# A change to a kernel

A Trainium2 kernel in raw Bass. Each change is traced through the code before it is run; then its result is given, and at the end why.

## The inputs

From the reference program:

~~~python
D_MODEL = 1024
BATCH = 1
SEQ = 512
DEPTH = 2
DEC_BATCH = 1
DEC_SEQ = 32
PAST_LEN = 512
CHUNK = 64
N_RET_HEADS = 4
RET_DK = 128
RET_DV = 256
RET_ROPE_THETA = 10000.0
N_DIFF_HEADS = 8
DIFF_HD = 64
DIFF_ROT = DIFF_HD // 4
ROPE_THETA = 500000.0
Q_BLOCK = 128
D_FF = 2816
CONV_W = 3
EPS = 1e-6
RET_QK = N_RET_HEADS * RET_DK
RET_V = N_RET_HEADS * RET_DV
DIFF_W = N_DIFF_HEADS * 2 * DIFF_HD
SPLITS = (RET_QK, RET_QK, RET_V, RET_V, DIFF_W, DIFF_W, DIFF_W, D_MODEL, D_MODEL)
IN_W = sum(SPLITS)
kernel_name = 'hybrid_retention_diffattn_streaming_step'
_drawn_inputs = setup_inputs
def setup_inputs(seed: int = 0) -> dict:
    key = jax.random.key(seed)
    ks = jax.random.split(key, 24)
    def nrm(k, shape, scale):
        return jax.random.normal(k, shape, jnp.float32) * scale
    return {
        'x_prompt': nrm(ks[0], (BATCH, SEQ, D_MODEL), 1.0),
        'x_sample': nrm(ks[1], (DEC_BATCH, DEC_SEQ, D_MODEL), 1.0),
        'cache_k': nrm(ks[2], (DEPTH, DEC_BATCH, PAST_LEN, N_DIFF_HEADS, 2 * DIFF_HD), 1.0),
        'cache_v': nrm(ks[3], (DEPTH, DEC_BATCH, PAST_LEN, N_DIFF_HEADS, 2 * DIFF_HD), 1.0),
        'state_ret': nrm(ks[4], (DEPTH, DEC_BATCH, N_RET_HEADS, RET_DK, RET_DV), 0.5),
        'state_conv': nrm(ks[5], (DEPTH, DEC_BATCH, CONV_W - 1, 2 * D_FF), 1.0),
        'norm1_g': 1.0 + nrm(ks[6], (DEPTH, D_MODEL), 0.05),
        'w_in': nrm(ks[7], (DEPTH, D_MODEL, IN_W), D_MODEL ** -0.5),
        'ret_norm_g': 1.0 + nrm(ks[8], (DEPTH, RET_DV), 0.05),
        'q_norm_g': 1.0 + nrm(ks[9], (DEPTH, DIFF_HD), 0.05),
        'k_norm_g': 1.0 + nrm(ks[10], (DEPTH, DIFF_HD), 0.05),
        'lambda_q1': nrm(ks[11], (DEPTH, DIFF_HD), 0.1),
        'lambda_k1': nrm(ks[12], (DEPTH, DIFF_HD), 0.1),
        'lambda_q2': nrm(ks[13], (DEPTH, DIFF_HD), 0.1),
        'lambda_k2': nrm(ks[14], (DEPTH, DIFF_HD), 0.1),
        'diff_norm_g': 1.0 + nrm(ks[15], (DEPTH, 2 * DIFF_HD), 0.05),
        'w_branch_a': nrm(ks[16], (DEPTH, RET_V, D_MODEL), RET_V ** -0.5),
        'w_branch_b': nrm(ks[17], (DEPTH, DIFF_W, D_MODEL), DIFF_W ** -0.5),
        'w_out': nrm(ks[18], (DEPTH, D_MODEL, D_MODEL), D_MODEL ** -0.5),
        'norm2_g': 1.0 + nrm(ks[19], (DEPTH, D_MODEL), 0.05),
        'w_up': nrm(ks[20], (DEPTH, D_MODEL, 2 * D_FF), D_MODEL ** -0.5),
        'conv_w': nrm(ks[21], (DEPTH, CONV_W, 2 * D_FF), CONV_W ** -0.5),
        'conv_b': nrm(ks[22], (DEPTH, 2 * D_FF), 0.02),
        'w_down': nrm(ks[23], (DEPTH, D_FF, D_MODEL), D_FF ** -0.5),
    }
def setup_inputs(seed=0):
    import zlib
    import numpy as np
    out = dict(_drawn_inputs(seed))
    spreads = {}
    factors = {'conv_b': 2.787}
    for name, (base, spread) in spreads.items():
        noise = np.random.default_rng([zlib.crc32(name.encode()), seed]).standard_normal(out[name].shape)
        drawn = base * np.exp(spread * noise) if base else spread * noise
        out[name] = __import__('jax').numpy.asarray(drawn.astype(out[name].dtype))
    for name, factor in factors.items():
        out[name] = (out[name] * factor).astype(out[name].dtype)
    return out
~~~

## The kernel

This version passes the check below. Parts that the changes do not touch are left out, as marked.

~~~python
from contextlib import ExitStack, contextmanager
import numpy as np
import concourse.bass as bass
from concourse import mybir
F32 = mybir.dt.float32
F32R = mybir.dt.float32r
ALU = mybir.AluOpType
ACT = mybir.ActivationFunctionType
AX = mybir.AxisListType.X
ds = bass.ds
P = 128
DEPTH = 2
D_MODEL = 1024
SEQ = 512
DEC = 32
PAST = 512
TOK = SEQ + DEC
HALF = TOK // 2
NT = SEQ // P
TILES = NT + 1
# ... lines 21 to 28 left out
UC = 256
# ... lines 30 to 116 left out
    def at(self, sem, key=None, k=None):
        if k is None:
            k = self.known.keys[(self.phase, sem, key)] if self.known else 1
        k = max(k, self.waited.get(sem, k))
        if sem in self.pending and k > self.waited[sem]:
            self.settle()
        self.waited[sem] = k
        self.pending.add(sem)
        if self.known is None:
            return self.handles(sem), 1
        c = self.known
        if self.phase == "P":
            return self.handles(sem), k
        value = c.per.get("P", {}).get(sem, 0) + k
        if self.phase == "end":
            return self.handles(sem), value + DEPTH * c.layer(sem)
        value += c.start(self.phase).get(sem, 0)
        if c.layer(sem):
            value = self.layer * c.layer(sem) + value
        each = c.per.get(self.phase, {}).get(sem, 0)
        if self.index is not None and each:
            value = self.index * each + value
        return self.handles(sem), value
    def own(self):
        sem, k = self.last or (self.step, self.here.get(self.step, 0))
        return self.at(sem, k=k)
# ... lines 143 to 159 left out
def program(nc, A, known):
# ... lines 161 to 163 left out
    with ctx:
# ... lines 165 to 182 left out
        hl1 = sb("hl1", [P, KC, 2, TOK], F32R)
        xs = sb("xs", [P, KC, 2, DEC], F32R)
# ... lines 185 to 189 left out
        at = 0
# ... lines 191 to 222 left out
        rawq = sb("rawq", [P, TILES, UC], F32, base)
        rk = rawq
# ... lines 225 to 261 left out
            th = sb("th", [P, GP], F32, s)
            af = sb("af", [P, GP], F32, s)
            cs = sb("cs", [P, 4, 2 * FB], F32, s)
            csT = sb("csT", [2 * FB, 4, P], F32, s)
        ps = ctx.enter_context(nc.psum_tensor("ps", [P, 4096], F32))
# ... lines 267 to 272 stand in the diff
        def pv(bank, rows, n, off=0):
            return ps[0:rows, BANK[bank] + off:BANK[bank] + off + n]
        UNITS = dict(S=1, D=4, R=11, M=16, F=FB + KC, G=FB + KC)
        FIRST = dict(S=0, D=1, R=17, M=28, F=44, G=55)
        LEN = dict(S=[UNIT], D=[UNIT] * 4, R=[UNIT] * 11, M=[UNIT] * 16, F=[UNIT] * FB + [DU] * KC, G=[UNIT] * FB + [DU] * KC)
# ... lines 278 to 300 left out
        def kv_store(S, e, l, i, name, buf):
            dst = A[f"new_{name}_prompt"][ds(l, 1), 0, :, ds(i * 2, 2), :].rearrange("a (c p) h d -> p (a c) h d", p=P)
            e.dma_start(dst, buf[:, 0:NT, :].rearrange("p c (h d) -> p c h d", h=2)).then_inc(*S.up("kv_out", (name, 0), n=16))
            dst = A[f"new_{name}_sample"][ds(l, 1), 0, :, ds(i * 2, 2), :].rearrange("a s h d -> s a h d")
            e.dma_start(dst, buf[0:DEC, NT:TILES, :].rearrange("p c (h d) -> p c h d", h=2)).then_inc(
                *S.up("kv_out", (name, 4), n=16))
        def sync_program(S):
# ... lines 308 to 320 left out
            with S.layers() as l:
                for phase, _ in ORDER:
                    with S.body(phase) as i:
# ... lines 324 to 329 left out
                        if phase == "D":
                            for j, what in enumerate(us):
                                load_unit(phase, j, what)
                                if j == 1:
                                    e.wait_ge(*S.at("o_ready", k=0))
                                    e.wait_ge(*S.at("t_ready", k=0))
# ... lines 336 to 339 left out
                        elif phase == "R":
                            for j, what in enumerate(us):
                                load_unit(phase, j, what)
                                if j == 1:
                                    e.wait_ge(*S.at("pe_step", k=0))
                                    e.wait_ge(*S.at("dve_step", k=0))
                                    e.wait_ge(*S.at("act_step", k=0))
                                    e.wait_ge(*S.at("act_free_t", k=0))
                                    e.wait_ge(*S.at("dve_free_t", k=0))
                                    e.wait_ge(*S.at("dve_free_o", k=0))
# ... lines 350 to 368 left out
            e.wait_ge(*S.at("kv_out", k=0))
# ... lines 370 to 373 left out
        def pool_program(S):
# ... lines 375 to 395 left out
            with S.layers() as l:
                with S.body("S"):
                    lo("S", 1)
                    norm_power("t")
                    for s in ("act_step", "dve_step", "cs_out"):
                        e.wait_ge(*S.at(s, k=0))
                    S.settle()
                    e.memset(rawq[:, NT, :], 0.0).then_inc(*S.up("pool_step", "zeroed"))
# ... lines 404 to 438 left out
        def pe_program(S):
# ... lines 440 to 453 left out
            def mm_bank():
                tile[0] += 1
                return f"mm{(tile[0] - 1) % 2}"
# ... lines 457 to 467 left out
            def t_tile(j, col, half, X, act=0, dve=0, bank=None, chunk=None, last=None, first=False):
# ... lines 469 to 472 left out
                for c in range(KC):
                    w0 = c * UC + col * P
                    hi, lo = (X[:, c, v, half * HALF:(half + 1) * HALF] for v in (0, 1))
# ... lines 476 to 478 left out
                    if chunk:
                        chunk(c, half)
# ... lines 481 to 492 left out
            def spread(bank, other):
# ... lines 494 to 500 left out
                ins.then_inc(*S.up("s_ready", "spread"))
            def n_tile(j, m, X, XS, act=0, dve=0, chunk=None, bank=None):
                bank = bank or mm_bank()
                acquire(bank, act, dve)
                if m < NT:
                    out = pv(bank, P, UC)
                    for c in range(KC):
                        hi, lo = (X[:, c, v, m * P:(m + 1) * P] for v in (0, 1))
                        wh, wl = (w[:, slot(S.phase, j), c * UC:(c + 1) * UC] for w in (whi, wlo))
                        if m == 0:
                            weights(j, c)
                        if chunk:
                            chunk(c, int(m > 1))
                        e.matmul(out, hi, wh, start=(c == 0), stop=False)
                        e.matmul(out, hi, wl, start=False, stop=False)
                        ins = e.matmul(out, lo, wh, start=False, stop=(c == KC - 1))
                    ready(ins, ("N", j, m))
                else:
                    out = pv(bank, 2 * DEC, UC)
                    for c in range(KC):
                        st = XS[:, c, :, :].rearrange("p v s -> p (v s)")
# ... lines 522 to 535 stand in the diff
                acquire(bank, act, dve)
                for m in range(TILES):
                    ins = e.transpose(pv(bank, P, ROWS[m], m * P), src(m), ident[0:ROWS[m], 0:ROWS[m]])
                ins.then_inc(*S.up("s_ready", key))
            S.prime("mm_ready", 1)
            S.prime("pe_step", 1)
            S.prime("o_ready", 1)
            S.prime("t_ready", 1)
            S.prime("s_ready", 1)
            e.wait_ge(*S.at("pool_step", "one"))
            with S.layers():
                with S.body("S"):
                    start()
                    for c in range(KC):
                        weights(0, c)
                        for m in range(NT):
# ... lines 552 to 554 left out
                            hi, lo = (hl1[:, c, v, m * P:(m + 1) * P] for v in (0, 1))
# ... lines 556 to 559 left out
                            if c == KC - 1:
                                ready(ins, ("N", 0, m))
                    stats("t")
                    e.wait_ge(*S.at("xs_ready", "xs"))
                    out = pv(S_BANKS[NT], 2 * DEC, UC)
                    for c in range(KC):
                        st = xs[:, c, :, :].rearrange("p v s -> p (v s)")
                        e.matmul(out, st, whi[:, 0, c * UC:(c + 1) * UC], start=(c == 0), stop=False)
                        ins = e.matmul(out, st, wlo[:, 0, c * UC:(c + 1) * UC], start=False, stop=(c == KC - 1))
# ... lines 569 to 576 stand in the diff
                        for c in range(NT):
                            ins = e.transpose(pv("t", P, P, c * P), kc_n[:, c, :], ident)
                        ins.then_inc(*S.up("t_ready", ("kc", hh)))
                    def queries(m):
                        if m == 1:
                            e.wait_ge(*S.at("tables", k=0))
# ... lines 583 to 589 stand in the diff
                        for kind, t, c in FILL[filled[0]:filled[0] + n]:
                            u = 2 if kind == "g" else 3
                            if t == 0 and kind != "s":
                                weights(u, c)
                            if c == 0:
# ... lines 595 to 597 left out
                            if kind == "g":
                                out = pv(bank, P, HALF)
                                w0 = c * UC + (t // 2) * P
                                hi, lo = (hl1[:, c, v, (t % 2) * HALF:(t % 2 + 1) * HALF] for v in (0, 1))
# ... lines 602 to 606 left out
                            elif kind == "q":
                                out = pv(bank, P, UC)
                                hi, lo = (hl1[:, c, v, t * P:(t + 1) * P] for v in (0, 1))
# ... lines 610 to 613 left out
                                keys = [("N", 3, t)]
                            else:
                                out = pv(bank, 2 * DEC, UC)
                                st = xs[:, c, :, :].rearrange("p v s -> p (v s)")
                                e.matmul(out, st, whi[:, s, c * UC:(c + 1) * UC], start=(c == 0), stop=False)
                                ins = e.matmul(out, st, wlo[:, s, c * UC:(c + 1) * UC], start=False, stop=(c == KC - 1))
                                keys = [("N", 3, NT), ("end", 3)]
# ... lines 621 to 629 left out
                    def scores(n):
# ... lines 631 to 644 left out
                        else:
                            acquire(bank, act=1)
                            e.wait_ge(*S.at("act_free_t", ("kc", hh)))
# ... lines 648 to 651 left out
                        ins.then_inc(*S.up("s_ready", ("s", n)))
                    def weighted(n):
                        hh, ib = steps[n]
                        e.wait_ge(*S.at("dve_step", ("a", n)))
                        if ib < NT:
# ... lines 657 to 659 left out
                            ins.then_inc(*S.up("t_ready", ("a", n)))
                        else:
# ... lines 662 to 665 left out
                                                  prob[0:2 * DEC, n % 2, c * P:c * P + ROWS[c]], ident[0:2 * DEC, 0:2 * DEC])
                            ins.then_inc(*S.up("t_ready", ("a", n)))
                    def values(n):
                        hh, ib = steps[n]
                        acquire("o", act=1)
# ... lines 671 to 678 stand in the diff
                        else:
                            e.wait_ge(*S.at("dve_free_t", ("aT", n)))
                            e.wait_ge(*S.at("dve_free_o", ("rest", "v")))
                            e.wait_ge(*S.at(f"cache_v{hh}", "in"))
                            for c in range(TILES):
# ... lines 684 to 686 left out
                        ins.then_inc(*S.up("o_ready", (hh, ib)))
# ... lines 688 to 702 left out
                with S.body("R"):
                    start()
                    tile[0] = 0
                    for hh in range(RET_HEADS):
                        u = 3 * hh - 1
                        if hh:
                            n_unit(u, hl1, xs)
                        n_unit(u + 1, hl1, xs)
# ... lines 711 to 713 left out
                        def rscores(jb):
# ... lines 715 to 722 left out
                            e.matmul(pv(bank, P, n, (jb % 2) * 512), krT[:, jb * P:(jb + 1) * P], qrT[:, jb * P:SEQ],
                                              start=True, stop=True).then_inc(*S.up("s_ready", ("ret", hh, jb)))
                        def outs(ib):
# ... lines 726 to 731 left out
                            ins.then_inc(*S.up(("t_ready", "o_ready")[ib % 2], ("o", hh, ib)))
                        j = u + 2
                        n_tile(j, 0, hl1, xs, dve=1, act=1)
                        rscores(0)
                        rscores(1)
                        n_tile(j, 1, hl1, xs, dve=1, act=1)
                        rscores(2)
                        rscores(3)
                        n_tile(j, 2, hl1, xs, dve=1, act=1)
# ... lines 741 to 744 left out
                        e.matmul(pv("s0", DEC, DEC), krT[:, SEQ:TOK], qrT[:, SEQ:TOK], start=True, stop=True).then_inc(
                            *S.up("s_ready", ("rets", hh)))
                        n_tile(j, 3, hl1, xs, dve=1, act=1)
                        outs(2)
                        outs(3)
                        n_tile(j, 4, hl1, xs, act=1, dve=2)
# ... lines 751 to 755 left out
                        e.matmul(pv("t", DEC, RET_DV), qx[:, :], sin[:, :], start=False, stop=True).then_inc(
                            *S.up("t_ready", ("os", hh)))
# ... lines 758 to 761 left out
                        ins.then_inc(*S.up("o_ready", ("sfin", hh)))
                        acquire("s1", dve=1)
                        e.matmul(pv("s1", P, RET_DV), kz[0:DEC, NT, :], vr[0:DEC, NT, :], start=True, stop=True).then_inc(
                            *S.up("s_ready", ("snew", hh)))
                with S.body("M"):
                    start()
                    tile[0] = 0
                    def t_unit(j, X, act=0, dve=0, before=None, chunk=None):
                        for t in range(4):
                            if before:
                                before(t)
                            t_tile(j, t // 2, t % 2, X, act, dve, bank=M_BANKS[t], chunk=chunk, first=(t == 0))
                    def ret_chunk(c):
                        if c == 0:
                            e.wait_ge(*S.at("act_step", k=0))
                        feature_transposes(lambda m: oret[0:ROWS[m], c, m, :], f"s{c % 2}", ("ret", c), 1, 1)
                    spread("s0", "s0b")
                    for j in range(4):
                        t_unit(j, hl1, dve=1, before=(lambda t, j=j: ret_chunk(4 * (j - 2) + t)) if j >= 2 else None)
# ... lines 781 to 791 left out
                    for u in range(4):
                        t_unit(4 + u, hl2, dve=1, before=lambda t, u=u: dif_chunk(2 * u + t // 2) if t % 2 else None,
                               chunk=ret_ready if u == 0 else None)
# ... lines 795 to 801 left out
                    for u in range(4):
                        t_unit(8 + u, hl1, dve=1, chunk=dif_ready if u == 0 else None)
# ... lines 804 to 810 left out
                def feed_forward(phase):
                    start()
                    for j in range(FB):
                        for t in range(4):
                            t_tile(j, 1 - t // 2, t % 2, hl1, dve=1 + t % 2, bank=UP_BANKS[j % 2][t], last=(t == 3), first=(t == 0),
                                   chunk=half_ready if phase == "F" and j == 0 and t < 2 else None)
# ... lines 817 to 820 left out
                    def conv_rows():
                        acquire("o", dve=1)
                        e.wait_ge(*S.at("act_step", ("cs", FB - 1)))
                        for q in range(4):
                            ins = e.transpose(pv("o", 2 * FB, P, q * P), cs[:, q, :], ident)
                        ins.then_inc(*S.up("o_ready", "cs"))
# ... lines 827 to 872 left out
        def act_program(S):
# ... lines 874 to 892 left out
            def rest_copy(bank, key, prev, scaled=True):
                e.wait_ge(*S.at("mm_ready", key))
                e.wait_ge(*(S.at(*prev) if prev else S.at("dve_step", k=0)))
                e.wait_ge(*S.own())
                src = ps[DEC:2 * DEC, BANK[bank]:BANK[bank] + UC]
                e.activation(rest[:, :], src, ACT.Copy, scale=rs1[DEC:2 * DEC, NT:TILES] if scaled else 1.0).then_inc(
                    *S.up(f"act_free_{bank}", ("rest",) + key))
            def norm_hi(c, part, g):
                h = span(part)
                S.settle()
                e.activation(hl1[:, c, 0, h], x[:, c, h], ACT.Copy, scale=g).then_inc(*S.up("h_hi", ("hi", c, part)))
# ... lines 904 to 914 left out
            def sample_copies():
                e.wait_ge(*S.at("h_lo", k=0))
                e.wait_ge(*S.at("h_hi", k=0))
                e.activation(xs[:, :, :, :].rearrange("p c v s -> p (c v) s"),
                             hl1[:, :, :, SEQ:TOK].rearrange("p c v s -> p (c v) s"), ACT.Copy).then_inc(*S.up("xs_ready", "xs"))
            for b in BANK:
                S.prime(f"act_free_{b}", 1)
            S.prime("act_step", 1)
            for s in ("kv_out", "st_out0", "st_out1", "cs_out"):
# ... lines 924 to 932 left out
            e.activation(hr[:, 0:1], one[:, :], ACT.Square).then_inc(*S.up("act_step"))
# ... lines 934 to 943 left out
            e.activation(aT[:, 0, 0:2 * DEPTH], aT[:, 0, 8:8 + 2 * DEPTH], ACT.Exp).then_inc(*S.up("act_step", key="lexp"))
            with S.layers() as l:
                with S.body("S"):
# ... lines 947 to 950 left out
                    for m in range(NT):
                        e.wait_ge(*S.at("mm_ready", ("N", 0, m)))
                        e.activation(rawq[:, m, :], pv(S_BANKS[m], P, UC), ACT.Copy, scale=rs1[:, m:m + 1]).then_inc(
                            *S.up(f"act_free_{S_BANKS[m]}", ("q", m)))
                    rest_copy(S_BANKS[NT], ("N", 0, NT), None)
                with S.body("D") as p:
                    def square(buf, name):
                        e.wait_ge(*S.own())
# ... lines 959 to 971 stand in the diff
                            if m < NT:
                                e.wait_ge(*S.at("mm_ready", ("N", u, m)))
                                e.activation(buf[:, m, :], pv(bank, P, UC), ACT.Copy, scale=rs1[:, m:m + 1]).then_inc(
                                    *S.up(f"act_free_{bank}", (name, m)))
                            else:
                                rest_copy(bank, ("N", u, m), prev)
                                prev = (f"dve_free_{bank}", ("rest", name))
                            if u == 0 and m == 0:
                                square(rawq, "q")
                            if u == 1 and m == 0:
                                e.wait_ge(*S.at("dve_free_o", ("rest", "k")))
                                e.wait_ge(*S.at("dve_step", ("ss", "q")))
                                square(rawk, "k")
                            if u == 1 and m == 1:
                                hi("D", 2, 0)
                                hi("D", 2, 1)
                            if u == 1 and m == 2:
                                e.wait_ge(*S.at("pool_step", k=0))
                                for hh in range(2):
                                    e.wait_ge(*S.at("s_ready", ("q", hh)))
                                    e.activation(qdT[:, hh, :], pv(f"s{hh}", P, TOK), ACT.Copy,
                                                 scale=DIFF_HD ** -0.5).then_inc(*S.up(f"act_free_s{hh}", ("q", hh)))
                    e.wait_ge(*S.at("t_ready", ("kc", 0)))
                    e.activation(kcT[:, :], pv("t", P, PAST), ACT.Copy).then_inc(*S.up("act_free_t", ("kc", 0)))
                    cache_load(S, e, l, p, 1, "k")
                    def take_filled(n):
                        for kind, tt in filled_at(n):
                            if (kind, tt) == ("g", 1):
# ... lines 1000 to 1006 stand in the diff
                                e.activation(mer[:, ds(p * 2 + tt // 2, 1), (tt % 2) * HALF:(tt % 2 + 1) * HALF].rearrange("p a b -> p (a b)"),
                                             pv(bank, P, HALF), ACT.Copy).then_inc(*S.up(f"act_free_{bank}", ("ga", tt)))
                                if tt == 3:
# ... lines 1010 to 1023 stand in the diff
                        b = n % 2
                        e.wait_ge(*S.at("dve_step", ("max", n)))
                        if n >= 2:
                            e.wait_ge(*S.at("t_ready", ("a", n - 2)))
                        e.wait_ge(*S.own())
                        if ib < NT:
                            k = (ib + 1) * P
                            for c in range(2):
# ... lines 1032 to 1034 left out
                                if c == 0:
                                    i.then_inc(*S.up("act_step"))
# ... lines 1037 to 1042 left out
                    def turn(n):
                        hh, ib = steps[n]
                        e.wait_ge(*S.at("t_ready", ("a", n)))
                        if n >= 2:
                            e.wait_ge(*S.at("o_ready", steps[n - 2]))
                        e.wait_ge(*S.own())
                        if ib < NT:
                            e.activation(aT[:, n % 2, 0:(ib + 1) * P], pv("t", P, (ib + 1) * P), ACT.Copy).then_inc(
                                *S.up("act_free_t", ("aT", n)))
                        else:
                            v = pv("t", P, TILES * 2 * DEC).rearrange("p (c n) -> p c n", c=TILES)
                            e.activation(aTt[:, 0:NT, :], v[:, 0:NT, DEC:2 * DEC], ACT.Copy).then_inc(*S.up("act_free_t"))
                            e.activation(aTt[0:DEC, NT, :], v[0:DEC, NT, DEC:2 * DEC], ACT.Copy).then_inc(
                                *S.up("act_free_t", ("aTt", n)))
                    def out(n):
                        hh, ib = steps[n]
                        r = ROWS[ib]
                        e.wait_ge(*S.at("o_ready", (hh, ib)))
# ... lines 1061 to 1066 left out
                    for hh in range(2):
                        e.wait_ge(*S.at("s_ready", ("k", hh)))
# ... lines 1069 to 1074 left out
                    e.wait_ge(*S.at("dve_free_o", ("rest", "v")))
                    e.wait_ge(*S.own())
                    kv_store(S, e, l, p, "v", vd)
                    for n in range(10):
                        if n == 6:
                            e.wait_ge(*S.at("t_ready", ("kc", 1)))
                            e.wait_ge(*S.own())
                            e.activation(kcT[:, :], pv("t", P, PAST), ACT.Copy).then_inc(*S.up("act_free_t", ("kc", 1)))
# ... lines 1083 to 1088 left out
                        if n == 5:
                            e.wait_ge(*S.at("o_ready", (0, NT)))
# ... lines 1091 to 1093 left out
                with S.body("R"):
                    prev = None
                    t = 0
                    for s in ("dve_step", "s_ready", "o_ready", "t_ready", "dve_free_t", "dve_free_o", "dve_free_s0", "dve_free_s1", "dve_free_mm0",
                              "dve_free_mm1", "kv_out"):
                        e.wait_ge(*S.at(s, k=0))
                    def scale_ret(hh, m):
# ... lines 1101 to 1103 left out
                        e.activation(v, v, ACT.Copy, scale=rsr[0:r, m:m + 1]).then_inc(
                            *S.up("act_step", key=("oret", hh) if m == NT else None))
                    for hh in range(RET_HEADS):
                        for u, buf in ((0, rk), (1, vr), (2, gs)):
                            if hh == 0 and u == 0:
                                continue
                            for m in range(TILES):
                                bank = f"mm{t % 2}"
                                t += 1
                                j = 3 * hh + u - 1
                                if m == 0 and hh and u == 0:
                                    e.wait_ge(*S.at("dve_step", ("kz", hh - 1)))
                                    e.wait_ge(*S.at("s_ready", ("qk", hh - 1, 1)))
                                if m == 0 and hh and u == 1:
                                    e.wait_ge(*S.at("s_ready", ("snew", hh - 1)))
                                if m == 0 and hh and u == 2:
                                    e.wait_ge(*S.at("dve_free_t", ("os", hh - 1)))
                                    e.wait_ge(*S.at("dve_free_o", ("o", hh - 1, 3)))
# ... lines 1122 to 1125 left out
                                if m < NT:
                                    e.wait_ge(*S.at("mm_ready", ("N", j, m)))
# ... lines 1128 to 1134 left out
                                else:
                                    rest_copy(bank, ("N", j, m), prev, scaled=u < 2)
                                    prev = (f"dve_free_{bank}", ("rest", hh, u))
                                    if u == 2:
                                        e.wait_ge(*S.at(f"dve_free_{bank}", ("gsum", hh)))
                                        e.wait_ge(*S.own())
                                        e.activation(gs[0:DEC, NT, :], rest[:, 0:UC], ACT.Tanh, scale=hr[0:DEC, NT:TILES]).then_inc(
                                            *S.up("act_step", key=("gs", hh)))
# ... lines 1143 to 1149 left out
                            if u == 1:
                                for v, dst in ((0, qrT), (1, krT)):
                                    e.wait_ge(*S.at("s_ready", ("qk", hh, v)))
# ... lines 1153 to 1156 left out
                        e.wait_ge(*S.at("o_ready", ("sfin", hh)))
# ... lines 1158 to 1170 left out
                with S.body("M"):
                    for j in range(16):
                        kind = j // 4
                        if kind == 0:
                            for tt in range(4):
# ... lines 1176 to 1181 left out
                                if j >= 2:
                                    c = 4 * (j - 2) + tt
                                    g = column(l, RET_G + c % 2)
                                    e.wait_ge(*S.at("s_ready", ("ret", c)))
# ... lines 1186 to 1196 left out
                                if tt % 2:
                                    c = 2 * j + tt // 2
                                    e.wait_ge(*S.at(f"dve_free_{M_BANKS[tt]}", ("gb", j, tt)))
                                    e.wait_ge(*S.own())
                                    e.activation(tb[:, c, :], tb[:, c, :], ACT.Tanh).then_inc(*S.up("act_step", key=("gb", c)))
                                    e.wait_ge(*S.at("dve_step", ("ga", c)))
                                    e.wait_ge(*S.own())
                                    e.activation(mer[:, c, :], mer[:, c, :], ACT.Tanh).then_inc(*S.up("act_step", key=("ga", c)))
                        elif kind == 1:
# ... lines 1206 to 1208 left out
                            for c in (2 * u, 2 * u + 1):
                                e.wait_ge(*S.at("s_ready", ("dif", c)))
# ... lines 1211 to 1214 left out
                                e.activation(hl1[:, c, 0, :], pv(f"s{c % 2}", P, TOK), ACT.Copy, scale=gd[:, ds(l, 1)]).then_inc(
                                    *S.up(f"act_free_s{c % 2}", ("dif", c)))
                        elif kind == 2:
                            u = j - 8
                            for tt in range(4):
# ... lines 1220 to 1223 left out
                                e.wait_ge(*S.at("dve_step", ("mer", j, tt)))
# ... lines 1225 to 1242 left out
                def feed_forward(phase):
# ... lines 1244 to 1256 left out
                    def half_tanh(j):
                        e.wait_ge(*S.at("dve_step", ("taps", j, 1)))
                        e.wait_ge(*S.own())
                        e.activation(th[:, :], ca[:, 1, :], ACT.Tanh, scale=0.5).then_inc(*S.up("act_step", key=("th", j)))
                    def gated_hi(j):
                        e.wait_ge(*S.at("dve_step", ("af", j)))
                        e.wait_ge(*S.own())
                        e.activation(act[:, j, 0, :], af[:, :], ACT.Copy).then_inc(*S.up("act_step", key=("ahi", j)))
                    def last_rows(j):
                        for q in range(2):
                            c0 = SEQ if q == 0 else TOK + 2
                            e.wait_ge(*S.own())
                            e.activation(cs[:, 2 * q:2 * q + 2, :].rearrange("p t (s c) -> p s t c", s=2)[:, :, :, j],
                                         up[:, j % 2, :, c0:c0 + 2], ACT.Copy).then_inc(*S.up("act_step", key=("cs", j) if q else None))
# ... lines 1271 to 1306 left out
                    for u in range(1, KC):
# ... lines 1308 to 1311 left out
                        if u == 2:
                            e.wait_ge(*S.at("dve_free_o", "cs"))
# ... lines 1314 to 1337 left out
        def dve_program(S):
# ... lines 1339 to 1350 left out
            def spread_copy(bank, scale):
                e.wait_ge(*S.at("s_ready", "spread"))
# ... lines 1353 to 1392 left out
                e.tensor_tensor(v[:, 0:2, :], v[:, 0:2, :], v[:, 2:4, :], ALU.mult).then_inc(*S.up("dve_step"))
# ... lines 1394 to 1396 left out
            e.wait_ge(*S.at("act_step", "lexp"))
# ... lines 1398 to 1404 left out
                e.tensor_tensor(lam[:, l:l + 1], lam[:, l:l + 1], lamc[:, l:l + 1], ALU.subtract).then_inc(*S.up("dve_step"))
# ... lines 1406 to 1408 left out
                e.tensor_copy(sgn[DEC:2 * DEC, l:l + 1], lam[0:DEC, l:l + 1]).then_inc(*S.up("dve_step"))
            for l in range(DEPTH):
                e.wait_ge(*S.own())
                e.tensor_tensor(gd[:, l:l + 1], vecs[:, l, 18:19], lamc[:, 2 + l:3 + l], ALU.mult).then_inc(*S.up("dve_step"))
            with S.layers() as l:
                def sample_sum(buf, bank, key, *name):
                    e.wait_ge(*S.at(f"act_free_{bank}", ("rest",) + key))
                    e.wait_ge(*S.own())
                    e.scalar_tensor_tensor(out=buf, in0=pv(bank, DEC, UC), scalar=rs1[0:DEC, NT:TILES], in1=rest[:, 0:UC],
                                           op0=ALU.mult, op1=ALU.add).then_inc(*S.up(f"dve_free_{bank}", ("rest",) + name))
                with S.body("S"):
                    norm_mean("t")
                    e.wait_ge(*S.at("pool_step", "zeroed"))
                    sample_sum(rawq[0:DEC, NT, :], S_BANKS[NT], ("N", 0, NT), "q")
                    e.wait_ge(*S.at("rs_ready", "rstd"))
                    e.tensor_scalar(hr[:, :], rs1[:, :], 0.5, None, ALU.mult).then_inc(*S.up("dve_step"))
                with S.body("D") as p:
                    lreg = l
                    e.wait_ge(*S.at("pool_step", k=0))
                    def qk_sums(name):
                        e.wait_ge(*S.at("act_step", ("sq", name)))
# ... lines 1430 to 1449 left out
                        e.tensor_tensor(t1, x2, s, ALU.mult).then_inc(*S.up("dve_step"))
                        e.wait_ge(*S.own())
                        e.tensor_tensor(t2, x1, s, ALU.mult).then_inc(*S.up("dve_step"))
                        e.wait_ge(*S.own())
                        e.tensor_tensor(x1, x1, c, ALU.mult).then_inc(*S.up("dve_step"))
                        e.wait_ge(*S.own())
                        e.tensor_tensor(x2, x2, c, ALU.mult).then_inc(*S.up("dve_step"))
                        e.wait_ge(*S.own())
                        e.tensor_tensor(x1, x1, t1, ALU.subtract).then_inc(*S.up("dve_step"))
                        e.wait_ge(*S.own())
                        e.tensor_tensor(x2, x2, t2, ALU.add).then_inc(*S.up("dve_step", key=("rope", name)))
                    qk_sums("q")
                    qk_apply(rawq, "q", 0, lambda: sample_sum(rawk[0:DEC, NT, :], "o", ("N", 0, 4), "k"))
                    qk_sums("k")
                    qk_apply(rawk, "k", 1)
                    sample_sum(vd[0:DEC, NT, :], "o", ("N", 1, 4), "v")
# ... lines 1466 to 1468 left out
                        e.tensor_copy(qs[rows, :, c * DEC:(c + 1) * DEC], qdT[rows, :, SEQ:TOK]).then_inc(*S.up("dve_step", key=("qs", c)))
                    steps = [(hh, ib) for hh in range(2) for ib in range(TILES)]
                    def maxes(n):
                        hh, ib = steps[n]
                        b = n % 2
                        e.wait_ge(*S.at("s_ready", ("s", n)))
# ... lines 1475 to 1515 left out
                    def weights_of_sample(n):
# ... lines 1517 to 1519 left out
                        e.wait_ge(*S.at("act_free_t", ("aTt", n)))
                        if n > 5:
                            e.wait_ge(*S.at("o_ready", (0, NT)))
# ... lines 1523 to 1528 left out
                    maxes(0)
                    maxes(1)
                    for n in range(10):
                        combine(n)
                        if n + 2 < 10:
# ... lines 1534 to 1540 stand in the diff
                        t0 = 15 * hh - 5
                        if hh == 0:
                            for s in ("s_ready", "o_ready", "t_ready", "kv_out", "act_step", "act_free_t", "act_free_mm0", "act_free_mm1", "dve_free_mm0"):
                                e.wait_ge(*S.at(s, k=0))
                        else:
                            sample_sum(rk[0:DEC, NT, :], f"mm{(t0 + 4) % 2}", ("N", 3 * hh - 1, 4), hh, 0)
                            for m in (2, 3):
                                e.wait_ge(*S.at(f"act_free_mm{(t0 + m) % 2}", ("rk", hh, m)))
                        if hh:
                            e.wait_ge(*S.at("t_ready", ("os", hh - 1)))
                        rv = rk[:, :, :].rearrange("p m (v d) -> p m v d", v=2)
# ... lines 1552 to 1554 left out
                        if hh:
                            e.wait_ge(*S.at("s_ready", ("snew", hh - 1)))
                        e.wait_ge(*S.own())
                        e.tensor_tensor(t1, x2, s, ALU.mult).then_inc(*S.up("dve_step"))
                        e.wait_ge(*S.own())
                        e.tensor_tensor(t2, x1, s, ALU.mult).then_inc(*S.up("dve_step"))
                        e.wait_ge(*S.own())
                        e.tensor_tensor(x1, x1, c, ALU.mult).then_inc(*S.up("dve_step"))
                        e.wait_ge(*S.own())
                        e.tensor_tensor(x2, x2, c, ALU.mult).then_inc(*S.up("dve_step"))
                        e.wait_ge(*S.own())
                        e.tensor_tensor(x1, x1, t1, ALU.subtract).then_inc(*S.up("dve_step"))
                        e.wait_ge(*S.own())
                        e.tensor_tensor(x2, x2, t2, ALU.add).then_inc(*S.up("dve_step", key=("rope", hh)))
# ... lines 1569 to 1571 left out
                        sample_sum(vr[0:DEC, NT, :], f"mm{(t0 + 9) % 2}", ("N", 3 * hh, 4), hh, 1)
# ... lines 1573 to 1576 left out
                        def gate(m):
                            bank = f"mm{(t0 + 10 + m) % 2}"
# ... lines 1579 to 1583 left out
                        def decayed(jb):
                            n = SEQ - jb * P
                            bank = ("s0", "s1")[jb // 2]
                            e.wait_ge(*S.at("s_ready", ("ret", hh, jb)))
# ... lines 1588 to 1610 left out
                        e.wait_ge(*S.at("s_ready", ("rets", hh)))
# ... lines 1612 to 1617 left out
                        bank = f"mm{(t0 + 14) % 2}"
                        e.wait_ge(*S.at(f"act_free_{bank}", ("rest", "N", 3 * hh + 1, 4)))
# ... lines 1620 to 1622 left out
                        e.wait_ge(*S.at("act_step", ("gs", hh)))
# ... lines 1624 to 1628 left out
                        e.wait_ge(*S.at("s_ready", ("snew", hh)))
# ... lines 1630 to 1635 left out
                        e.wait_ge(*S.at("act_free_t", ("os", hh)))
# ... lines 1637 to 1640 left out
                        e.tensor_tensor(rsr[:, :], rsr[:, :], rs1[:, :], ALU.mult).then_inc(*S.up("dve_step", key=("rsr", hh)))
                with S.body("M"):
                    e.wait_ge(*S.at("act_free_o", k=0))
                    e.wait_ge(*S.at("act_free_t", k=0))
                    def sums_of_dif(q):
                        e.wait_ge(*S.at("act_step", ("sqd", q)))
# ... lines 1647 to 1702 left out
                    for u in range(4):
                        j = 4 + u
                        for t in range(4):
                            bank = M_BANKS[t]
                            c, h0 = 2 * u + t // 2, (t % 2) * HALF
                            if t % 2:
                                e.wait_ge(*S.at(f"act_free_s{c % 2}", ("dif", c)))
                                e.wait_ge(*S.own())
                                e.scalar_tensor_tensor(out=hl1[:, c, 1, :], in0=pv(f"s{c % 2}", P, TOK), scalar=gd[:, ds(l, 1)],
                                                       in1=hl1[:, c, 0, :].bitcast(F32), op0=ALU.mult, op1=ALU.subtract).then_inc(
                                    *S.up(f"dve_free_s{c % 2}", ("lo", "dif", c)))
                            e.wait_ge(*S.at("mm_ready", ("T", j, t // 2, t % 2)))
                            if t % 2 == 0:
                                e.wait_ge(*S.at("act_step", ("ga", c)))
# ... lines 1717 to 1722 left out
                    for u in range(4):
                        j = 8 + u
                        for t in range(4):
# ... lines 1726 to 1728 left out
                            e.wait_ge(*S.at("act_step", ("gb", c)))
# ... lines 1730 to 1737 left out
                            e.wait_ge(*S.at("act_step", ("mhi", j, t)))
# ... lines 1739 to 1748 left out
                def feed_forward(phase):
# ... lines 1750 to 1765 left out
                    def taps(j, s):
                        e.wait_ge(*S.at("act_step", ("tap0", j, s)))
# ... lines 1768 to 1772 left out
                    def gated(j):
                        e.wait_ge(*S.at("act_step", ("th", j)))
# ... lines 1775 to 1777 left out
                    def product(j):
                        if j:
                            e.wait_ge(*S.at("act_step", ("ahi", j - 1)))
# ... lines 1781 to 1783 left out
                    def product_lo(j):
                        e.wait_ge(*S.at("act_step", ("ahi", j)))
# ... lines 1786 to 1791 left out
                    e.wait_ge(*S.at("act_step", k=0))
# ... lines 1793 to 1797 left out
                    for j in range(FB):
                        if j >= 2:
                            e.wait_ge(*S.at("act_step", ("cs", j - 2)))
# ... lines 1801 to 1814 left out
                    for n in range(2 * KC):
# ... lines 1816 to 1828 left out
                        if n == 2:
                            e.wait_ge(*S.at("o_ready", "cs"))
# ... lines 1831 to 1924 left out
~~~

## The check

Each version is built for the chip and then run in the instruction-level simulator with its race detector on. The run must end, and the outputs must be finite and agree with the reference within bounds. A version can fail by a data race, a semaphore race, a deadlock, NaN or inf, wrong values, a read of memory that it has not written, or a refusal by the build. The simulator fills memory that was never written with NaN and refuses most reads of bytes that still belong to an earlier tile.

## Change 1, to the kernel above

~~~diff
--- before.py
+++ after.py
@@ -267,6 +267,7 @@
         BANK = dict(mm0=0, mm1=512, s0=1024, s0b=1536, s1=2048, s1b=2560, t=3072, o=3584)
         UP_BANKS = (("s0", "s1", "s0b", "s1b"), ("mm0", "mm1", "t", "o"))
         M_BANKS = ("mm0", "mm1", "t", "o")
+        D_BANKS = dict(k=("mm0", "mm1", "t", "mm0", "o"), v=("mm1", "mm0", "mm1", "mm0", "o"))
         S_BANKS = ("o", "s0", "s1", "s0b", "s1b")
         def down_bank(n):
             return ("mm0", "mm1", "t")[(n + 2) % 3]
@@ -522,14 +523,14 @@
                         e.matmul(out, st, whi[:, slot(S.phase, j), c * UC:(c + 1) * UC], start=(c == 0), stop=False)
                         ins = e.matmul(out, st, wlo[:, slot(S.phase, j), c * UC:(c + 1) * UC], start=False, stop=(c == KC - 1))
                     ready(ins, ("N", j, m), ("end", j))
-            def n_unit(j, X, XS, dve=False, before=None, after=None, chunk=None, last_bank=None):
+            def n_unit(j, X, XS, dve=False, before=None, after=None, chunk=None, banks=(None,) * TILES):
                 for m in range(TILES):
                     if before:
                         before(m)
                     if m == NT:
-                        n_tile(j, m, X, XS, act=1, dve=1, bank=last_bank)
+                        n_tile(j, m, X, XS, act=1, dve=1, bank=banks[m])
                     else:
-                        n_tile(j, m, X, XS, act=int(not dve), dve=int(dve), chunk=chunk if m in (0, 2) else None)
+                        n_tile(j, m, X, XS, act=int(not dve), dve=int(dve), chunk=chunk if m in (0, 2) else None, bank=banks[m])
                     if after:
                         after(m)
             def feature_transposes(src, bank, key, act, dve):
@@ -569,8 +570,8 @@
                     ready(ins, ("N", 0, NT), ("end", 0))
                 with S.body("D"):
                     start()
-                    tile[0] = 0
-                    n_unit(0, hl1, xs, last_bank="o")
+                    tile[0] = 1
+                    n_unit(0, hl1, xs, banks=D_BANKS["k"])
                     def cached_keys(hh):
                         e.wait_ge(*S.at(f"cache_k{hh}", "in"))
                         acquire("t", act=1)
@@ -583,7 +584,7 @@
                             e.wait_ge(*S.at("dve_step", ("rope", "q")))
                             for hh in range(2):
                                 feature_transposes(lambda m: rawq[0:ROWS[m], m, hh * P:(hh + 1) * P], f"s{hh}", ("q", hh), 1, 0)
-                    n_unit(1, hl1, xs, after=queries, last_bank="o")
+                    n_unit(1, hl1, xs, after=queries, banks=D_BANKS["v"])
                     cached_keys(0)
                     filled = [0, None]
                     def fill(n):
@@ -671,8 +672,8 @@
                         if ib < NT:
                             e.wait_ge(*S.at("act_free_t", ("aT", n)))
                             if n == 0:
-                                e.wait_ge(*S.at("act_free_mm1", ("v", 3)))
-                                e.wait_ge(*S.at("act_free_mm0", ("v", 2)))
+                                e.wait_ge(*S.at("act_free_mm0", ("v", 3)))
+                                e.wait_ge(*S.at("act_free_mm1", ("v", 2)))
                             for jb in range(ib + 1):
                                 ins = e.matmul(pv("o", P, HW), aT[:, n % 2, jb * P:(jb + 1) * P],
                                                vd[:, jb, hh * HW:(hh + 1) * HW], start=(jb == 0), stop=(jb == ib))
@@ -959,13 +960,13 @@
                         e.activation(prob[:, :, :].rearrange("p a b -> p (a b)")[:, 0:TILES * UC],
                                      buf[:, :, :].rearrange("p a b -> p (a b)"), ACT.Square).then_inc(
                                          *S.up("act_step", key=("sq", name)))
-                    for s in ("dve_step", "dve_free_o", "kv_out", "o_ready", "t_ready", "dve_free_mm0", "dve_free_s1b",
+                    for s in ("dve_step", "dve_free_o", "kv_out", "o_ready", "t_ready", "dve_free_mm1", "dve_free_s1b",
                               "act_free_mm0", "act_free_mm1", "act_free_t", "act_free_o", "act_free_s0", "act_free_s1"):
                         e.wait_ge(*S.at(s, k=0))
                     prev = None
                     for u, (name, buf) in enumerate((("k", rawk), ("v", vd))):
                         for m in range(TILES):
-                            bank = f"mm{m % 2}" if m < NT else "o"
+                            bank = D_BANKS[name][m]
                             if m == 0 and u == 0:
                                 hi("D", 1, 0)
                                 hi("D", 1, 1)
@@ -1000,7 +1001,7 @@
                                 hi("D", 3, 0)
                                 hi("D", 3, 1)
                             if kind == "g":
-                                bank = f"mm{tt % 2}"
+                                bank = f"mm{(tt + 1) % 2}"
                                 e.wait_ge(*S.at("mm_ready", ("T", 2, tt // 2, tt % 2)))
                                 e.wait_ge(*S.own())
                                 S.settle()
@@ -1010,14 +1011,14 @@
                                     hi("D", 4, 0)
                                     hi("D", 4, 1)
                             elif kind == "q":
-                                bank = f"mm{tt % 2}"
+                                bank = f"mm{(tt + 1) % 2}"
                                 e.wait_ge(*S.at("mm_ready", ("N", 3, tt)))
                                 if tt == 0:
                                     e.wait_ge(*S.at("s_ready", ("q", 1)))
                                 e.activation(rawq[:, tt, :], pv(bank, P, UC), ACT.Copy, scale=rs1[:, tt:tt + 1]).then_inc(
                                     *S.up(f"act_free_{bank}", ("q'", tt)))
                             else:
-                                rest_copy("mm0", ("N", 3, NT), prev)
+                                rest_copy("mm1", ("N", 3, NT), prev)
                     steps = [(hh, ib) for hh in range(2) for ib in range(TILES)]
                     def exps(n):
                         hh, ib = steps[n]
@@ -1534,7 +1535,7 @@
                             maxes(n + 2)
                         weights_of_sample(n)
                     e.wait_ge(*S.at("s_ready", ("q", 1)))
-                    sample_sum(rawq[0:DEC, NT, :], "mm0", ("N", 3, 4), "q'")
+                    sample_sum(rawq[0:DEC, NT, :], "mm1", ("N", 3, 4), "q'")
                 with S.body("R"):
                     for hh in range(RET_HEADS):
                         head = hh
~~~

### Trace

**Step 1. The hunks in order.**
- Hunk 1 adds `D_BANKS`: k = mm0, mm1, t, mm0, o and v = mm1, mm0, mm1, mm0, o.
- Hunk 2 replaces `last_bank` in `n_unit` with a `banks` tuple, passed for every tile.
- Hunk 3 sets `tile[0] = 1` in D on PE and gives unit 0 the k banks.
- Hunk 4 gives unit 1 the v banks.
- Hunk 5 swaps the semaphores in `values(0)`: (v,3) on `act_free_mm0`, (v,2) on `act_free_mm1`.
- Hunk 6 changes ACT's D entry list from `dve_free_mm0` to `dve_free_mm1` and takes the bank from `D_BANKS`.
- Hunk 7 changes the filled g tiles on ACT to `mm{(tt + 1) % 2}`.
- Hunk 8 does the same for the q tiles and moves the rest tile to mm1.
- Hunk 9 moves DVE's last D instruction, `sample_sum(rawq[0:DEC, NT, :], ...)`, to mm1, so its increment moves from `dve_free_mm0` to `dve_free_mm1`.

**Step 2. PE and ACT bank agreement in units 0 and 1.** PE passes `banks[m]` into `n_tile`, where `bank = bank or mm_bank()` takes the given name. ACT evaluates `D_BANKS[name][m]`. Unit 0 gives mm0, mm1, t, mm0, o on both engines, and unit 1 gives mm1, mm0, mm1, mm0, o on both. Other `n_unit` callers, such as `n_unit(u, hl1, xs)` in R, get `(None,) * TILES`. That tuple has five entries for m = 0..4, so `mm_bank()` is still used there. The names and indices agree.

**Step 3. The rotation in the fill.** Does PE start the fill on the bank ACT expects? Unit tiles no longer call `mm_bank()`, so `tile[0]` is still 1 when the fill begins. The first call makes it 2 and returns `mm{1 % 2}` = mm1. ACT at g, tt = 0 has `mm{(0+1)%2}` = mm1. Four g tiles go mm1, mm0, mm1, mm0; four q tiles repeat that; the ninth call gives mm1. ACT's `rest_copy("mm1", ("N", 3, NT), prev)` and DVE's `"mm1"` match. The choice inside fill (lines 595 to 597) is left out, but the printed counter produces this sequence if it calls `mm_bank()` per tile. The agreement holds on that reading.

**Step 4. Bank t as a matmul target.** Tile (0, 2) uses columns 3072 to 3327 of `ps`, 256 fp32 and one KiB of a 2 KiB bank. `n_tile` calls `acquire("t", 1, 0)`, and ACT releases it with `S.up(f"act_free_{bank}", (name, m))`, here `act_free_t`. Can `cached_keys(0)` overwrite t before that read? It calls `acquire("t", act=1)` first. The body of `acquire` is left out. Its arguments match the number of releases of each use (one by ACT here), so a later acquire covers this one. The group begins with `start=(c == 0)`, which clears the old bits as the Trainium skill's PSUM page describes. Nothing else in t is open between these uses.

**Step 5. `values(0)`.** v tile 2 is mm1 and tile 3 is mm0. The waits name `act_free_mm0` with ("v", 3) and `act_free_mm1` with ("v", 2). Both keys exist under those semaphores, as ACT increments them. The earlier v tiles are ahead of these on the same semaphores and the same FIFO. This closes.

**Step 6. Bank o and `rest`.** Both m = 4 tiles stay in o. `prev` after k is `("dve_free_o", ("rest", "k"))`, which orders DVE's read of `rest` before ACT rewrites it. Across D iterations the last reader of `rest` is the q' `sample_sum`, now on `dve_free_mm1`. The entry list on ACT names `dve_free_mm1` with k=0, which covers it. That same wait orders the q' write of `rawq` before ACT's `square(rawq, "q")`, and DVE's later `qk_sums("q")` waits for `act_step ("sq", "q")`. Between D iterations all is ordered.

**Step 7. From the last D iteration into R, on DVE.** Who else relied on the q' increment being on `dve_free_mm0`? In R, DVE uses `rk`, and `rk = rawq` is the same buffer. For hh = 0 the entry list is `"s_ready", "o_ready", "t_ready", "kv_out", "act_step", "act_free_t", "act_free_mm0", "act_free_mm1", "dve_free_mm0"`. The last name is a semaphore DVE itself increments. Before the change, it waited for q', DVE's final D instruction. The diff leaves this list alone, and the increment has moved to `dve_free_mm1`, which is absent. In D, `dve_free_mm0` now has no DVE increment, so that wait is met by earlier phases' counts.

**Step 8. Can another wait cover it?** The first dependent instruction is `e.tensor_tensor(t1, x2, s, ALU.mult)`, with rv spanning all of `rk[:, :, :]`, tile NT included. The printed rope form reads x2 from that view (its slicing lines 1552 to 1554 are left out). Before it stands `e.wait_ge(*S.own())`. `own` uses `self.last or (self.step, self.here.get(self.step, 0))`. If `last` is cleared at a new body, this waits for `dve_step` at its phase-start count. The q' write increments `dve_free_mm1`, not `dve_step`, so this wait would pass with q' still in flight. The code that sets or clears `last` is left out; the entry lists that name an engine's own semaphores (ACT's `act_free_*` in D, DVE's `dve_free_mm0` in R) point to a clearing.

**Step 9. Indirect paths.** `act_free_mm1` k=0 includes ACT's `rest_copy`, which comes before q', not after. `act_step` k=0 holds only ACT work before R. PE's `s_ready`, `o_ready` and `t_ready` at k=0 belong to D, and no printed PE line in D waits for the q' release. ACT does wait for `dve_free_mm1` at R entry, but DVE waits for no R increment of ACT before the hh = 0 rope. The `if hh` waits are skipped at hh = 0. No printed path remains.

**Step 10. Does queue order suffice?** The Trainium skill's Vector engine page states that the DRAIN does not make a same-engine read after write safe: without a semaphore the tail of a just written tile was seen stale. The q' write of `rawq[0:DEC, NT, :]` is followed by a read of those bytes by the next DVE compute instruction, with no intervening one. The in-place rope write of x1 and x2 comes later, behind `dve_step` waits. The exposed pair is q' write then first rope read.

**Step 11. Deadlock and values.** No new wait lacks an increment: `dve_free_mm0` in R is met by past counts, and the (v, m) keys exist. Values would be right if the operations ran in order. Nothing points to the build refusing the kernel.

**Step 12. Weighing.** The PE, ACT and DVE bank changes agree with one another. The unchanged DVE entry list of R still names the old semaphore, so the last `sample_sum` of D and the first rope multiply of R are unordered on `rawq`, in each layer. The detector should report this as a data race; stale values would be second. The remaining doubt is whether `S.own()` carries `last` into the new body. The forecast is a data race.

Verdict before the run: it fails with a data race (chance of passing: 10 in 100).

### Result

The version failed with a data race.

~~~text
RaceCondition: Single-core race (core 0)
READ(rawq) without proper synchronization with prior op WRITE(rawq) which is DVE instruction #345, but this READ is only synchronized with DVE instructions through #344.
Prior Instruction I-16517 : DVE TensorScalarPtr wait:S[dve_free_t]>=R[DVE_tmp_16514] out=[dt.float32@rawq_set+1024:[[1280, 32], [1, 256]]] in=[dt.float32@ps_set+512:[[4096, 32], [1, 256]], dt.float32@rs1_set+4:[[5, 32], [1, 1]], dt.float32@rest_set:[[256, 32], [1, 256]]] op0=AluOpType.mult reverse0=False op1=AluOpType.add reverse1=False apply_transpose=False is_tensor_scalar_addr=False is_scalar_tensor_tensor=True is_tensor_tensor_scan=False negate_second_output=False  update:S[dve_free_mm1]++1
Current Instruction I-16564 : DVE TensorTensor wait:S[dve_step]>=R[DVE_tmp_16561] out=[dt.float32@sT_set:[[1280, 128], [1, 640]]] in=[dt.float32@rawq_set+64:[[1280, 128], [128, 10], [1, 64]], dt.float32@small_set+448:[[1004, 128], [64, 5], [0, 2], [1, 64]]] op=AluOpType.mult  update:S[dve_step]++1
~~~

## Trying a fix

Step 7 found this fault. WRITE #345, I-16517, is the q' `sample_sum` that updates `dve_free_mm1`; READ I-16564 is R's first rope multiply, synchronized only through #344. The `hh == 0` entry list must name `dve_free_mm1`.

~~~diff
--- before.py
+++ after.py
@@ -1542,5 +1542,5 @@
                         t0 = 15 * hh - 5
                         if hh == 0:
-                            for s in ("s_ready", "o_ready", "t_ready", "kv_out", "act_step", "act_free_t", "act_free_mm0", "act_free_mm1", "dve_free_mm0"):
+                            for s in ("s_ready", "o_ready", "t_ready", "kv_out", "act_step", "act_free_t", "act_free_mm0", "act_free_mm1", "dve_free_mm1"):
                                 e.wait_ge(*S.at(s, k=0))
                         else:
~~~

With k=0 in R the wait counts every D increment of `dve_free_mm1`, so the q' write lands before the rope reads `rawq`. DVE issued that increment earlier and it depends on nothing in R, so no deadlock arises. ACT's R entry list already names both bank semaphores. The remaining risk is a later race hidden by this one, perhaps in left-out lines that still assume the old banks; that risk looks small. Chance of passing: 88 in 100.

The patched version passed the check.

The pass confirms that the wait on `dve_free_mm1` orders the q' write before the rope, and that no further race was hidden behind the first in this check; the patched version was not run on a chip. The patch cures the fault: it replaces one name, keeps the whole change and gives up only the overlap of those two instructions, which was the fault. The printed code shows no other place to mend.

## Why change 1 failed

The deciding rule comes from the Trainium skill's Vector engine page: the DRAIN does not make a same-engine read after write safe, and the tail of a just written tile was measured stale with no semaphore between two consecutive DVE instructions. The rope multiply reads that tail too, but its pattern first passes over 512 elements per partition of the other tiles, so whether a chip would read stale bytes is open (not run); no rule guarantees the order.

Before the change, the q' increment and the last name in R's entry list were the same semaphore, and that protected these lines.

The trace in hindsight. The deciding steps that hold are 7, 8 and 10. The result settles the open point about `S.own()`: the read's own wait is on `dve_step`, so it does not carry the q' increment into the new body. Steps 3 and 4 also leaned on left-out lines (the fill's bank choice and the body of `acquire`). The patched version's pass is consistent with both readings without printing those lines.

To carry over. When a change moves an instruction's increment to another semaphore, check every later wait that relied on it through the old one, the same engine's own entry lists and uses of the buffer under an alias such as `rk = rawq` included.
